# A change to a kernel

A Trainium2 kernel in raw Bass. Each change is traced through the code before it is run; then its result is given, and at the end why.

## The inputs

From the reference program:

~~~python
D_MODEL = 1024
BATCH = 1
SEQ = 256
DEPTH = 2
D_MIX = D_MODEL
SB_HEAD_DIM = 64
SB_HEADS = (D_MIX // 2) // SB_HEAD_DIM
SB_WIDTH = SB_HEADS * SB_HEAD_DIM
SB_BLOCK = 128
GLA_HEADS = 4
GLA_DV = (D_MIX // 2) // GLA_HEADS
GLA_DK = GLA_DV // 2
GLA_K_WIDTH = GLA_HEADS * GLA_DK
GLA_V_WIDTH = GLA_HEADS * GLA_DV
GLA_RANK = 16
GLA_GATE_NORM = 16.0
GLA_CHUNK = 64
D_IN_PROJ = 3 * SB_WIDTH + 2 * GLA_K_WIDTH + 2 * GLA_V_WIDTH + GLA_RANK
N_GROUPS = 4
EXPERTS_PER_GROUP = 8
TOP_K_IN_GROUP = 2
D_EXPERT = 256
N_MOD = 6
EPS = 1e-6
MIX_WIDTH = D_MODEL
LRU_WIDTH = MIX_WIDTH // 2
LRU_BLOCKS = 8
LRU_BLOCK_DIM = LRU_WIDTH // LRU_BLOCKS
CONV_WIDTH = 4
LRU_C = 8.0
N_HEADS = 8
HEAD_DIM = (MIX_WIDTH - LRU_WIDTH) // N_HEADS
N_KV = 2
Q_PER_KV = N_HEADS // N_KV
NSA_WIDTH = N_HEADS * HEAD_DIM
KV_WIDTH = N_KV * HEAD_DIM
N_BRANCHES = 3
CMP_BLOCK = 32
CMP_STRIDE = 16
SEL_BLOCK = 64
SEL_TOPN = 16
WINDOW = 512
Q_BLOCK = 128
FORCE_BONUS = 1e4
NEG = -1e30
PEER_HEADS = 8
def setup_inputs(seed=0):
    out = dict(first_inputs(seed))
    for name, value in second_inputs(seed + 1).items():
        if name != "x":
            out[name + "_2"] = value
    return out
def setup_inputs(seed=0):
    import zlib
    import numpy as np
    out = dict(_drawn_inputs(seed))
    spreads = {}
    factors = {'norm_mix': 2.733,
     'b_gk': 2.932,
     'q_gain': 8.0,
     'k_gain': 4.769,
     'gla_gain': 4.872,
     'b_router_grp': 11.707,
     'b_router_exp': 3.533,
     'lru_ba_2': 28.909,
     'lru_bx_2': 8.0,
     'cmp_pos_k_2': 30.392,
     'cmpk_b1_2': 48.414,
     'cmpk_b2_2': 64.0,
     'cmp_pos_v_2': 4.316,
     'cmpv_b1_2': 6.258,
     'cmpv_b2_2': 4.376,
     'gn_lru_g_2': 14.565,
     'gn_nsa_g_2': 15.355}
    for name, (base, spread) in spreads.items():
        noise = np.random.default_rng([zlib.crc32(name.encode()), seed]).standard_normal(out[name].shape)
        drawn = base * np.exp(spread * noise) if base else spread * noise
        out[name] = __import__('jax').numpy.asarray(drawn.astype(out[name].dtype))
    for name, factor in factors.items():
        out[name] = (out[name] * factor).astype(out[name].dtype)
    return out
~~~

## The kernel

This version passes the check below. Parts that the changes do not touch are left out, as marked.

~~~python
import itertools
import math
from contextlib import ExitStack
import numpy as np
import concourse.bass as bass
from concourse import mybir
F32 = mybir.dt.float32
U32 = mybir.dt.uint32
F32R = mybir.dt.float32r
ACT = mybir.ActivationFunctionType
ALU = mybir.AluOpType
AX = mybir.AxisListType
P = 128
D = 1024
KT = D // P
T = 256
TT = T // P
DEPTH = 2
NMOD = 6
SBH, SBD = 8, 64
GH, GDK, GDV, RANK, CHUNK = 4, 64, 128, 16, 64
NCH = T // CHUNK
NG, EPG = 4, 8
NE = NG * EPG
FE = 256
FT = FE // P
EPS = 1e-6
LT = 4
HD, NH, NKV, REP = 64, 8, 2, 4
CB, CS = 32, 16
NC = (T - CB) // CS + 1
NCP = 16
PH, PK, TOPK = 8, 128, 16
LN_EPS = 1e-5
ALPHA = (2 * DEPTH) ** 0.25
NEG = -1e30
SLOT = 1024
RING = 4
RING_AT = 32768
ARENA = RING_AT + 13824
TMW = 2 * NKV * HD + NH * 3
W1_IN, W1_OUT = 24, 8
LN_BANK = (6, 0)
W1_ORDER = [*range(16), *range(20, 24), *range(16, 20), *range(24, 32)]
ADA_FIRST, ADA_REST = 2 * KT, (NMOD - 2) * KT
ADA_RING, ADA_AT, ADA_HEAD = 6, 29440, 10
MOE_PAIRS = 3 * (NE - EPG)
MOE_RAW = 6
BIG_TILES = 2
TILES = BIG_TILES + NG - 1
SLOTS_N = TILES * P
W2_IN, W2_OUT, W2_Q = 20, 8, 16
P_ORDER = [0, 1, 4, 5, 8, 9, 6, 7, 2, 3]
W2_ORDER = [*(2 * j + q for j in P_ORDER for q in range(2)), *range(W2_IN, W2_IN + W2_OUT)]
OUT_BANK = (4, 5, 0, 1)
EARLY, EARLY_1, LATE = 36, 16, 4
GDEEP = 6
PEER_SLOTS = 2 * PK - EARLY
PEER_STEP = 4
def moe_units():
    units, turn = [], 0
    for j in range(EPG):
        for tile in range(BIG_TILES):
            units.append((turn, 0, j, tile))
        turn += 1
        if j < EPG // 2:
            for s in range(4 * j, 4 * j + 4):
                units.append((turn, 1 + s // EPG, s % EPG, BIG_TILES + s // EPG))
                turn += 1
        else:
            units.append((turn, NG - 1, 2 * (j - EPG // 2), TILES - 1))
            turn += 1
    return units
MU = moe_units()
NU = len(MU)
MU_LAST = {turn: u for u, (turn, _, _, _) in enumerate(MU)}
MU_OF = {turn: (place, e) for turn, place, e, _ in MU}
SHARED = {turn: n for n, turn in enumerate(turn for turn, (place, _) in MU_OF.items() if place == NG - 1)}
SPLIT_EXPERTS = len(MU_OF) - len(SHARED)
ADA_CALLS = [(0, 1), (0, 2), (0, 3), (0, NMOD), (1, 1), (1, 2), (1, 3), (1, NMOD)]
def split_order():
    order = [(0, 0), (0, 1), (0, 2), (1, 0), (1, 1), (1, 2)]
    for u in range(NU + 3):
        order += [(turn + 2, p) for turn, last in MU_LAST.items() for p in range(2) if u == last and turn + 2 in MU_OF]
        order += [(turn + 2, 2) for turn, last in MU_LAST.items() if u == last + 3 and turn + 2 in MU_OF]
    return order
RT_PE = {"logits": 1, "tokens": 2, "ranks": 3, "tokens_1": 4, "gather": 5, "shares": 11, "selT": 12, "out": 13}
RT_N = 16
GA_N = 6
RT_DVE = {"group": 1, "order": 2, "select": 4, "top": 5, "shares": 6, "cw": 7}
def load_order(order):
    order = list(order)
    for turn in SHARED:
        rest = [pair for pair in order if pair not in ((turn, 0), (turn, 1))]
        at = max(rest.index((turn - 2, 2)) + 1, order.index((turn, 1)) - 1)
        order = rest[:at] + [(turn, 0), (turn, 1)] + rest[at:]
    return order
LOAD_ORDER = load_order(split_order())
MOE_ORDER = [pair for pair in split_order() if pair[0] not in SHARED]
assert MOE_ORDER == [pair for pair in LOAD_ORDER if pair[0] not in SHARED]
MOE_AT = {pair: n for n, pair in enumerate(MOE_ORDER)}
assert len(MOE_ORDER) == MOE_PAIRS
def _layout(items):
    at, out = 0, {}
    for name, n in items:
        out[name] = (at, n)
        at += n
    return out, at
CST, CST_N = _layout([
    ("ident", P), ("ones", P), ("headblk", P), ("sufneg", P), ("negones", P), ("glamask", P), ("iota", P), ("anyc", TT),
])
TAB, TAB_N = _layout([("sbmask", 384), ("alibi0", NH * P), ("alibi1", NH * T), ("alibic", TT * NH * NCP)])
C1, C1_N = _layout([
    ("norm_mix", 8), ("norm_ffn", 8), ("b_ada", 48), ("b_gk", 2), ("q_gain", 1), ("k_gain", 1), ("gla_gain", 1),
])
C2, C2_N = _layout([
    ("b_in", W2_IN), ("conv_w", 16), ("conv_b", LT), ("lru_ba", LT), ("lru_bx", LT), ("lam", LT), ("gn_lru", LT),
    ("gn_nsa", LT), ("ln1_g", 8), ("ln1_b", 8), ("ln2_g", 8), ("ln2_b", 8), ("b1k", 1), ("b1v", 1), ("b2k", 1),
    ("pos_k", CB // 2), ("pos_v", CB // 2),
])
CMPW = 16 * HD
X2, X2_N = _layout([("w1k", CMPW), ("w1v", CMPW), ("w2k", 2 * HD), ("w2v", HD), ("wa", LT * P), ("wx", LT * P)])
SEMS = """x_load cst_load col_load row_load slot_done ada_used ada_acc ada_ps csilu pair_evac x_ready x_part norm_sq
norm_ss norm_rs scaled chunk_ok aux1_load glr_mm glr_ev gkz_mm gkz_ev sbv_ev gv_ev qk_sq qk_ss qk_rs qkn z_mm zm_ok
ln_ok lf_ok suf_mm arg_ok w_ok pv_mm outa_ev gl_ln gl_b gl_e1 gl_e2 gl_prod kend_mm kend_ev kv_mm states sc_mm
sc_ok o_mm o_sq o_ss o_rs grs mixb_ok rt_load rt_pe rt_dve rt_exp tok_hi tok_lo ga_hi ga_lo
st_ev mo_hi mo_lo up_mm silu_ok hh_ok tr_mm hht_hi hht_lo dn_mm ys_ev yb_hi yb_lo pair_gu pair_dn tm_load x2_load pads_zero tm_mm tm_ev xc_ok ri_mm ri_ev lam_e loga th_ok u_in sqrt_ok
ylru_ok blk_ok cmp_mm cmp_ev cc_mm cs_max cs_exp cs_ok ct_ev att_mm att_max
att_exp gvr_ok att_t att_tev nsa_mm g_sq g_ss g_rs mix2_ok ln_mu ln_c sk_load
ps_mm ps_ev pk_ci pk_ab pk_exp pk_top pk_t pk_tev pt_a pt_mm g_ev y2t z2_ok pk_ok p_ok ag_ok gelu_ok up_lo up_sum pw_ok tab_load hi_done
lo_done xs_ok y2_ev out_st""".split()
def program(nc, a, out, plan=None, dumps=None):
    plan = plan or [("mix", 0), ("moe", 0), ("mix", 1), ("moe", 1), ("nsa", 0), ("peer", 0), ("nsa", 1), ("peer", 1)]
    ctx = ExitStack()
    with ctx:
        def sb(name, shape, dt=F32):
            return ctx.enter_context(nc.sbuf_tensor(name, shape, dt))
        S = {n: ctx.enter_context(nc.semaphore(n)) for n in SEMS}
        slot_ready = [ctx.enter_context(nc.semaphore(f"slot_ready{i}")) for i in range(RING)]
        ada_ready = [ctx.enter_context(nc.semaphore(f"ada_ready{i}")) for i in range(ADA_RING)]
        raw_ready = [ctx.enter_context(nc.semaphore(f"raw_ready{i}")) for i in range(MOE_RAW)]
# ... lines 142 to 146 left out
        def rounded(name, base, at, dims):
            return nc.alloc_sbuf_tensor_at(name, [P, *dims], F32R, offset=place[base][0] + 4 * at)
        def slots(at, n):
            return arena[:, at:at + n * SLOT].rearrange("p (a b) -> p a b", b=SLOT)
# ... lines 151 to 161 left out
        csil = sb("csil", [P, KT])
        mods = sb("mods", [P, DEPTH, NMOD * KT])
        gas = sb("gas", [P, DEPTH, 2, KT])
        PS = ctx.enter_context(nc.psum_tensor("PS", [P, 8, 512], F32))
        def cc(name):
            o, n = CST[name]
            return cst[:, o:o + n]
        def c1(l, name, j=0, n=None):
            o, m = C1[name]
            return col1[:, l, o + j:o + (m if n is None else j + n)]
        def c2(l, name, j=0, n=None):
            o, m = C2[name]
            return col2[:, l, o + j:o + (m if n is None else j + n)]
# ... lines 175 to 188 left out
        ADA = area([("ring", (3, D)), ("acc", (NMOD, D))], RING_AT + 4 * SLOT)
        ADA_SLOT = [ADA["ring"][:, n] for n in range(3)] + [arena[:, ADA_AT + D * n:ADA_AT + D * n + D] for n in range(3)]
        M = area([
# ... lines 192 to 196 left out
        G = area([
# ... lines 198 to 216 left out
        E = area([("rs", (T,)), ("sq", (8, T))])
# ... lines 218 to 225 left out
        N = area([
# ... lines 227 to 240 left out
        L_ = area([("sq", (KT, T)), ("rs", (T,)), ("y", (TT, D))], 16384)
        Q = area([
# ... lines 243 to 249 left out
        GT = arena[:, 0:T * PK].rearrange("p (b t) -> p b t", t=T)
# ... lines 251 to 253 left out
        OB = hw[:, 4 * T:4 * T + GDEEP * PK].rearrange("p (a b) -> p a b", b=PK)
        OA = arena[:, RING_AT + 12288:RING_AT + 12288 + GDEEP * PK].rearrange("p (a b) -> p a b", b=PK)
# ... lines 256 to 263 left out
        def slot_base():
            at, got = 0, {}
            for k, l in plan:
                got[k, l] = at
                at += {"mix": W1_IN + W1_OUT, "moe": 0, "nsa": W2_IN + W2_OUT, "peer": W2_Q + EARLY + PEER_SLOTS}[k]
            return got, at
        BASE, _ = slot_base()
        BASE_SPLIT = {s: BASE[s] + W2_Q + EARLY for s in plan if s[0] == "peer"}
        def i_pos(i):
            return not isinstance(i, int)
        def after_split(n):
            for s, b in BASE_SPLIT.items():
                if b <= n < b + PEER_SLOTS:
                    return s
            return None
# ... lines 279 to 282 left out
        SIDX = {s: i for i, s in enumerate(plan)}
        TABS = {s: i for i, s in enumerate([s for s in plan if s[0] in ("mix", "nsa")])}
# ... lines 285 to 288 left out
        LN = {s: i for i, s in enumerate([s for s in plan if s[0] in ("nsa", "peer")])}
        def wait_x(eng, s, k):
            kind, l = plan[SIDX[s] - 1]
            if kind == "moe":
                eng.wait_ge(S["x_part"], 4 * l + k // 2 + 1)
            else:
                eng.wait_ge(S["chunk_ok"], KT * (SIDX[s] - 1) + k + 1)
        def gathered_part(n):
            if n < 2:
                return (slice(4 * n, 4 * n + 4), slice(0, T)), PS[:, 2 * n:2 * n + 2, :].rearrange("p a (b c) -> p (a b) c", c=T), None
            b = (4, 0, 2, 4)[n - 2]
            return (slice(2 * n - 4, 2 * n - 2), slice(T, SLOTS_N - P)), PS[:, b:b + 2, 0:T], PS[:, b:b + 2, T:T + P]
        def raw_sem(m):
            return raw_ready[m % MOE_RAW]
        def raw_count(l, m):
            return 16 * (2 * MOE_PAIRS // MOE_RAW * l + m // MOE_RAW + 1)
        def ada_step(n):
            part, n = divmod(n, ADA_FIRST + ADA_REST)
            if n < ADA_FIRST:
                return part, n % KT, n // KT
            return part, (n - ADA_FIRST) // 4, 2 + (n - ADA_FIRST) % 4
        def wait_slot(eng, n, i=0, per=0):
            eng.wait_ge(slot_ready[n % RING], 16 * (n // RING + 1) + 16 * per * i)
        UNITS = [(0, 0, 0), (0, 1, 0), (0, 1, 1), (1, 0, 0), (1, 1, 0), (1, 1, 1)]
        NUN = len(UNITS)
        def unit_heads(u):
            br, t, par = UNITS[u]
            return NH // (t + 1), P * (t + 1), 3 * NH * br + (NH + NH * par if t else 0)
        def unit_bank(u):
            return 4 + 2 * (u % 2)
# ... lines 319 to 337 left out
                    def weights(e, q):
                        src = ed[bass.ds(group[place] + e, 1), q] if p == 2 else eu[bass.ds(group[place] + e, 1), 2 * p + q]
                        return src.rearrange("a p n -> p (a n)")
# ... lines 341 to 358 left out
                def u(n, b, i=0, per=0):
                    src = a["u_t"][l, b] if isinstance(b, int) else a["u_t"][l, bass.ds(b, 1)].rearrange("a p n -> p (a n)")
                    load(n, src, i, per, ("peer", l))
                def v(n, b, i=0, per=0):
                    src = a["v_t"][l, :, b] if isinstance(b, int) else a["v_t"][l, :, bass.ds(b, 1)].rearrange("p a n -> p (a n)")
                    load(n, src, i, per, ("peer", l))
# ... lines 365 to 411 left out
            def ada(n0, n1):
                for n in range(n0, n1):
                    l, k, m = ada_step(n)
                    if n >= ADA_RING:
                        pool.wait_ge(S["ada_used"], n - ADA_RING + 1)
                    wk = a["w_ada"][l].rearrange("(k p) (m n) -> k m p n", p=P, n=D)
                    pool.dma_start(ADA_SLOT[n % ADA_RING], wk[k, m]).then_inc(ada_ready[n % ADA_RING], 16)
# ... lines 419 to 468 left out
        def _(act):
            A = nc.scalar.activation
            def root(s, rs, bank, eps):
                act.wait_ge(S["norm_ss"], SIDX[s] + 1)
                A(rs, PS[:, bank, 0:T], ACT.Ln, scale=1.0 / D, bias=eps)
                act.drain()
                A(rs, rs, ACT.Exp, scale=-0.5).then_inc(S["norm_rs"], 1)
# ... lines 476 to 490 left out
            def split_hi(s, n, i=0, per=0):
                m = BASE_SPLIT[s] + n
                wait_slot(act, m, i, per)
                if i_pos(i) or m >= RING:
                    act.wait_ge(S["slot_done"], m - RING + 1 + RING * per * i)
                A(w_hi[:, m % RING], ring[:, m % RING], ACT.Copy).then_inc(S["hi_done"], 1)
# ... lines 497 to 503 left out
                def evac(j):
                    act.wait_ge(S["slot_done"], n0 + 2 * j + 2)
                    A(dst[j], PS[:, (p0 + j) % 4, :].rearrange("p (a b) -> p a b", b=T), ACT.Copy).then_inc(S["pair_evac"], 1)
# ... lines 507 to 514 left out
                def weights(g):
                    act.wait_ge(S["arg_ok"], 2 * l + g + 1)
                    A(M[f"z{g}"], M[f"z{g}"], ACT.Exp).then_inc(S["w_ok"], 1)
# ... lines 518 to 578 left out
                def gathered(n):
                    act.wait_ge(S["rt_pe"], RT_N * l + RT_PE["gather"] + n)
                    at, src, plain = gathered_part(n)
                    if plain is not None:
                        A(hg_plain[:, at[0], SLOTS_N - P:SLOTS_N], plain, ACT.Copy)
                    A(hg_hi[:, at[0], at[1]], src, ACT.Copy).then_inc(S["ga_hi"], 1)
# ... lines 585 to 650 left out
            def bank_pair(b):
                return PS[:, b, :].rearrange("p (a b) -> p a b", b=T)
# ... lines 653 to 660 left out
                def evac(j):
                    act.wait_ge(S["slot_done"], n0 + 2 * j + 2)
                    for q in range(2):
                        i = 2 * P_ORDER[j] + q
                        last = A(N["p"][:, i], PS[:, j % 2, T * q:T * q + T], ACT.Identity, bias=c2(l, "b_in", i, 1))
                    last.then_inc(S["pair_evac"], 1)
# ... lines 667 to 673 left out
                def turned(u):
                    o, b = unit_heads(u)[2], unit_bank(u)
                    act.wait_ge(S["att_t"], NUN * l + u + 1)
                    A(N["pt"][:, o:o + NH], PS[:, b:b + 2, :].rearrange("p a (b c) -> p (a b) c", c=P), ACT.Copy).then_inc(S["att_tev"], 1)
                def heads_out(t):
                    act.wait_ge(S["nsa_mm"], TT * l + t + 1)
                    A(N["ynsa"][:, :, P * t:P * t + P], PS[:, t, :].rearrange("p (a b) -> p a b", b=P), ACT.Copy)
                    return A(N["sq"][:, 4:8, P * t:P * t + P], PS[:, t, :].rearrange("p (a b) -> p a b", b=P), ACT.Square)
                def rms(q, bank):
                    act.wait_ge(S["g_ss"], 2 * l + q + 1)
                    A(N["rs"][:, T * q:T * q + T], PS[:, bank, 0:T], ACT.Ln, scale=1.0 / 512, bias=LN_EPS)
                    act.drain()
                    A(N["rs"][:, T * q:T * q + T], N["rs"][:, T * q:T * q + T], ACT.Exp, scale=-0.5).then_inc(S["g_rs"], 1)
# ... lines 687 to 757 left out
                def early_gelu(e):
                    act.wait_ge(S["slot_done"], n0 + e + 1)
                    A(early[:, e], PS[:, 2 + e % 2, 0:T], ACT.Gelu_apprx_tanh).then_inc(S["gelu_ok"], 1)
# ... lines 761 to 769 left out
                def g_evac(g):
                    act.wait_ge(S["pt_mm"], T * l + 4 * g + 4)
                    A(GT[:, :, 4 * g:4 * g + 4], PS[:, 4 + g % 4, :].rearrange("p (t b) -> p b t", b=PK), ACT.Copy).then_inc(S["g_ev"], 1)
# ... lines 773 to 785 left out
                def first_hi(n):
                    act.wait_ge(S["ag_ok"], (8 + LATE) * l + 2 * n + 2)
                    split_hi(("peer", l), n)
# ... lines 789 to 824 left out
        def _(dve):
            V = nc.vector
            def ada(l, n0, n1):
                for n in range(l * (ADA_FIRST + ADA_REST) + n0, l * (ADA_FIRST + ADA_REST) + n1):
                    _, k, m = ada_step(n)
                    dve.wait_ge(ada_ready[n % ADA_RING], 16 * (n // ADA_RING + 1))
                    if k == 0:
                        V.tensor_scalar(ADA["acc"][:, m], ADA_SLOT[n % ADA_RING], csil[:, k:k + 1], None, ALU.mult).then_inc(S["ada_used"], 1)
                    else:
                        if m <= 2 or n == l * (ADA_FIRST + ADA_REST) + n0:
                            dve.drain()
                        V.scalar_tensor_tensor(ADA["acc"][:, m], ADA_SLOT[n % ADA_RING], csil[:, k:k + 1], ADA["acc"][:, m],
                                               ALU.mult, ALU.add).then_inc(S["ada_used"], 1)
                    if n - l * (ADA_FIRST + ADA_REST) + 1 in (KT, ADA_FIRST, ADA_FIRST + ADA_REST):
                        dve.drain().then_inc(S["ada_acc"], 1)
            def ada_mod(l, m0, m1, bank):
                mod, ga = mods[:, l], gas[:, l]
                dve.wait_ge(S["ada_ps"], ADA_CALLS.index((l, m1)) + 1)
                V.tensor_tensor(mod[:, KT * m0:KT * m1], PS[:, bank, KT * m0:KT * m1], c1(l, "b_ada", KT * m0, KT * (m1 - m0)), ALU.add)
                dve.drain()
                for q, name in ((0, "norm_mix"), (1, "norm_ffn")):
                    if m0 <= 3 * q + 1 < m1:
                        V.scalar_tensor_tensor(ga[:, q], mod[:, 24 * q + 8:24 * q + 16], 1.0, c1(l, name), ALU.add, ALU.mult)
                dve.drain()
            def norm(s, rs):
                dve.wait_ge(S["norm_rs"], SIDX[s] + 1)
                for k in range(KT):
                    last = V.tensor_tensor(h[:, k], x[:, k], rs, ALU.mult)
                    if SIDX[s]:
                        last.then_inc(S["scaled"], 1)
            def split_lo(s, n, i=0, per=0):
                m = BASE_SPLIT[s] + n
                dve.wait_ge(S["hi_done"], SPLIT[s] + n + 1 + RING * per * i)
                V.tensor_tensor(w_lo[:, m % RING], ring[:, m % RING], w_hi[:, m % RING].bitcast(F32), ALU.subtract)\
                    .then_inc(S["lo_done"], 1)
            def mix(l):
                s, n0, p0 = ("mix", l), BASE["mix", l], PAIR["mix", l]
                if l == 0:
# ... lines 863 to 865 left out
                    norm(s, M["rs"])
                    ada_mod(0, 0, 2, 6)
                    dve.drain().then_inc(S["scaled"], KT)
                else:
                    norm(s, M["rs"])
                rest = iter(range(ADA_FIRST, ADA_FIRST + ADA_REST))
                def ada_part(n):
                    got = list(itertools.islice(rest, n))
                    ada(l, got[0], got[-1] + 1)
                ada_part(4)
# ... lines 876 to 910 left out
                                                      M["sbmask"][:, at // 4:at // 4 + n].unsqueeze(1).to_broadcast([P, 4, n]), ALU.mult, ALU.add)
                    last.then_inc(S["zm_ok"], 1)
                def log_fail(g):
                    dve.wait_ge(S["ln_ok"], 2 * l + g + 1)
                    V.scalar_tensor_tensor(M[f"e{g}"], M[f"z{g}"], 0.0, M[f"e{g}"], ALU.max, ALU.add).then_inc(S["lf_ok"], 1)
                def argument(g):
                    b = 4 - 4 * g
                    dve.wait_ge(S["suf_mm"], 2 * l + g + 1)
                    V.tensor_tensor(M[f"z{g}"], PS[:, b:b + 3, :].rearrange("p a b -> p (a b)"), M[f"z{g}"], ALU.add).then_inc(S["arg_ok"], 1)
                dve.wait_ge(S["tab_load"], 16 * (TABS["mix", l] + 1))
                masked(0)
                ada_part(3)
                log_fail(0)
                masked(1)
                ada_part(2)
                argument(0)
                log_fail(1)
                ada_part(2)
                dve.wait_ge(S["sc_mm"], l + 1)
                V.tensor_tensor(G["sc"], PS[:, 4:6, :].rearrange("p a (b c) -> p (a b) c", c=P),
                                cc("glamask").unsqueeze(1).to_broadcast([P, 8, P]), ALU.mult).then_inc(S["sc_ok"], 1)
                argument(1)
                dve.wait_ge(S["kv_mm"], l + 1)
                st = G["st"]
                for c in range(NCH - 1):
                    for hh in range(GH):
                        o, q = GDK * (hh % 2), hh // 2
                        b, c0 = 6 - 2 * (c % 2), T * (c // 2)
                        kv = PS[o:o + GDK, b, c0 + P * q:c0 + P * q + P]
                        if c == 0:
                            last = V.tensor_copy(st[o:o + GDK, 0, hh], kv)
                        else:
                            last = V.scalar_tensor_tensor(st[o:o + GDK, c, hh], st[o:o + GDK, c - 1, hh],
                                                          G["eb"][o:o + GDK, 4 * q + c, CHUNK - 1:CHUNK], kv, ALU.mult, ALU.add)
                    if c < NCH - 2:
                        dve.drain()
                last.then_inc(S["states"], 1)
                ada_part(4)
                for g in range(2):
                    dve.wait_ge(S["pv_mm"], 2 * l + g + 1)
                    V.tensor_copy(M["mixT"][:, 2 * g:2 * g + 2], PS[:, 5 + g, :].rearrange("p (a b) -> p a b", b=T)).then_inc(S["outa_ev"], 1)
                dve.wait_ge(S["o_rs"], l + 1)
                dve.wait_ge(S["grs"], l + 1)
                o2 = M["qk"][:, 0:4]
                V.scalar_tensor_tensor(o2, o2, c1(l, "gla_gain"), M["rsq"][:, 4:8], ALU.mult, ALU.mult)
                dve.drain()
                V.tensor_tensor(M["mixT"][:, 4:8], o2, M["gr"], ALU.mult).then_inc(S["mixb_ok"], 1)
                if l == 0:
                    ada(1, 0, 4)
                ada_mod(l, 2, 3, 4)
                for j in range(4):
                    if l == 0 and j:
                        ada(1, 4 * j, 4 * j + 4)
                    if j == 2:
                        ada_mod(l, 3, NMOD, 5)
                    dve.wait_ge(S["slot_done"], n0 + W1_IN + 2 * j + 2)
                    for q in range(2):
                        k = 2 * j + q
                        last = V.scalar_tensor_tensor(x[:, k], PS[:, (p0 + 8 + j) % 4, T * q:T * q + T],
                                                      mods[:, l, 16 + k:17 + k], x[:, k], ALU.mult, ALU.add)
                    last.then_inc(S["pair_evac"], 1)
                dve.drain().then_inc(S["x_ready"], 1)
            def moe(l):
                norm(("moe", l), E["rs"])
                lg, sc = E["lg"], E["sc"]
                V.memset(lg[:, :, NG:8], NEG)
                V.memset(E["cnt"], -1.0)
                dve.wait_ge(S["rt_pe"], RT_N * l + RT_PE["logits"])
                rt = PS[:, 6, 0:TT * 64].rearrange("p (a b) -> p a b", b=64)
                V.tensor_copy(lg[:, :, 0:NG], rt[:, :, 0:NG])
                V.tensor_copy(lg[:, :, 8:8 + NE], rt[:, :, NG:NG + NE])
                dve.drain()
                for t in range(TT):
                    V.max(E["gm8"][:, t], lg[:, t, 0:8])
                dve.drain()
                for t in range(TT):
                    V.max_index(gi[:, t], E["gm8"][:, t], lg[:, t, 0:8])
                V.tensor_scalar(sc[:, :, 0:1], E["gm8"][:, :, 0:1], -1.0, None, ALU.mult)
                dve.drain()
                V.tensor_copy(E["gf"], gi[:])
                dve.drain()
                io = lambda n: cc("iota")[:, 0:n].unsqueeze(1).to_broadcast([P, TT, n])
                V.tensor_tensor(E["oh"], io(NG), E["gf"][:, :, 0:1].to_broadcast([P, TT, NG]), ALU.is_equal).then_inc(S["rt_dve"], 1)
                def token_rest(t):
                    dve.wait_ge(S["tok_hi"], TT * l + t + 1)
                    V.tensor_tensor(tok_lo[:, t], PS[:, 2 * t:2 * t + 2, :].rearrange("p a b -> p (a b)"), tok_hi[:, t].bitcast(F32),
                                    ALU.subtract).then_inc(S["tok_lo"], 1)
                token_rest(0)
                dve.wait_ge(S["rt_pe"], RT_N * l + RT_PE["ranks"])
                iota, bf, base = cc("iota"), E["bf"], E["base"]
                V.scalar_tensor_tensor(E["cnt"][:, 0:NG], iota[:, 0:NG], -0.125, PS[:, 6, 264:264 + NG], ALU.mult, ALU.add)
                dve.drain()
                V.max(E["cmax"], E["cnt"])
                dve.drain()
                V.max_index(bi[:], E["cmax"], E["cnt"])
                dve.drain()
                V.tensor_copy(bf, bi[:])
                dve.drain()
                V.tensor_scalar(first[:], bf[:, 0:NG], float(EPG), None, ALU.mult).then_inc(S["rt_dve"], 1)
                for i in range(1, NG):
                    V.tensor_scalar(base[:, i - 1], iota[:, 0:NG], bf[:, i:i + 1], float(P * (BIG_TILES + i - 1)), ALU.is_equal, ALU.mult)
                dve.drain()
                V.tensor_tensor(base[:, 0], base[:, 0], base[:, 1], ALU.add)
                dve.drain()
                V.tensor_tensor(base[:, 2], base[:, 2], base[:, 0], ALU.add)
                dve.drain()
                V.tensor_tensor(E["pr"], PS[:, 6, 256:264].rearrange("p (a b) -> p a b", b=NG),
                                base[:, 2].unsqueeze(1).to_broadcast([P, TT, NG]), ALU.add)
                dve.drain()
                V.tensor_tensor(E["pr"], E["pr"], E["oh"], ALU.mult)
                dve.drain()
                V.tensor_reduce(E["pos"], E["pr"], AX.X, ALU.add)
                dve.drain()
                for t in range(TT):
                    V.scalar_tensor_tensor(E["posm"][:, t], iota[:, 0:TILES], -float(P), E["pos"][:, t].to_broadcast([P, TILES]),
                                           ALU.mult, ALU.add)
                dve.drain()
                dve.wait_ge(S["rt_pe"], RT_N * l + RT_PE["tokens_1"])
                for t in range(TT):
                    V.tensor_tensor(sel[:, t, 0:TILES - 1], iota.unsqueeze(1).to_broadcast([P, TILES - 1, P]),
                                    E["posm"][:, t, 0:TILES - 1].unsqueeze(2).to_broadcast([P, TILES - 1, P]), ALU.is_equal)
                    V.tensor_tensor(sel[:, t, TILES - 1].rearrange("p (a b) -> p a b", b=P // 2),
                                    iota[:, 0:P // 2].unsqueeze(1).to_broadcast([P, 2, P // 2]),
                                    E["posm"][:, t, TILES - 1:TILES].unsqueeze(2).to_broadcast([P, 2, P // 2]), ALU.is_equal)\
                        .then_inc(S["rt_dve"], 1)
                token_rest(1)
                if l == 0:
                    ada_mod(1, 0, 2, 4)
                for t in range(TT):
                    ohb = E["oh"][:, t].unsqueeze(2).to_broadcast([P, NG, EPG])
                    V.tensor_tensor(E["tmp"][:, t].rearrange("p (g e) -> p g e", g=NG),
                                    lg[:, t, 8:8 + NE].rearrange("p (g e) -> p g e", g=NG), ohb, ALU.mult)
                dve.drain()
                for t in range(TT):
                    V.tensor_reduce(E["sel"][:, t], E["tmp"][:, t].rearrange("p (g e) -> p e g", g=NG), AX.X, ALU.add)
                dve.drain()
                for t in range(TT):
                    V.max(E["m8"][:, t], E["sel"][:, t])
                dve.drain()
                for t in range(TT):
                    V.max_index(ii[:, t], E["m8"][:, t], E["sel"][:, t])
                V.tensor_tensor(sc[:, :, 3:4], E["m8"][:, :, 1:2], E["m8"][:, :, 0:1], ALU.subtract)
                dve.drain()
                V.tensor_copy(E["if"], ii[:]).then_inc(S["rt_dve"], 1)
                def gathered(n):
                    dve.wait_ge(S["ga_hi"], GA_N * l + n + 1)
                    at, src, _ = gathered_part(n)
                    V.tensor_tensor(hg_lo[:, at[0], at[1]], src, hg_hi[:, at[0], at[1]].bitcast(F32), ALU.subtract).then_inc(S["ga_lo"], 1)
                def weights_lo(turn, p):
                    n = MOE_AT[turn, p]
                    for q in range(2):
                        m = 2 * n + q
                        dve.wait_ge(S["mo_hi"], 2 * MOE_PAIRS * l + m + 1)
                        hi, lo = (dn_hi[:, turn % 2, q], dn_lo[:, turn % 2, q]) if p == 2 else \
                            (gu_hi[:, turn % 2, 2 * p + q], gu_lo[:, turn % 2, 2 * p + q])
                        V.tensor_tensor(lo, raw[:, m % MOE_RAW], hi.bitcast(F32), ALU.subtract).then_inc(S["mo_lo"], 1)
                gathered(0)
                gathered(1)
                weights_lo(0, 0)
                weights_lo(0, 1)
                gathered(2)
                gathered(3)
                gathered(4)
                dve.wait_ge(S["rt_exp"], l + 1)
                V.tensor_scalar(sc[:, :, 4:5], sc[:, :, 2:3], 1.0, None, ALU.add)
                dve.drain()
                V.tensor_tensor(sc[:, :, 4:5], sc[:, :, 4:5], sc[:, :, 1:2], ALU.mult)
                dve.drain()
                V.reciprocal(sc[:, :, 5:6], sc[:, :, 4:5])
                dve.drain()
                V.tensor_tensor(sc[:, :, 6:7], sc[:, :, 5:6], sc[:, :, 2:3], ALU.mult)
                V.tensor_tensor(E["ew"], io(EPG), E["if"][:, :, 0:1].to_broadcast([P, TT, EPG]), ALU.is_equal)
                V.tensor_tensor(E["o2"], io(EPG), E["if"][:, :, 1:2].to_broadcast([P, TT, EPG]), ALU.is_equal)
                dve.drain()
                V.tensor_tensor(E["ew"], E["ew"], sc[:, :, 5:6].to_broadcast([P, TT, EPG]), ALU.mult)
                V.tensor_tensor(E["o2"], E["o2"], sc[:, :, 6:7].to_broadcast([P, TT, EPG]), ALU.mult)
                dve.drain()
                V.tensor_tensor(E["ew"], E["ew"], E["o2"], ALU.add).then_inc(S["rt_dve"], 1)
                weights_lo(0, 2)
                gathered(5)
                dve.wait_ge(S["rt_pe"], RT_N * l + RT_PE["shares"])
# ... lines 1092 to 1366 left out
                def weighted(c):
                    e = slice(4 * (c // 2) + 16 * (c % 2), 4 * (c // 2) + 16 * (c % 2) + 4)
                    V.tensor_tensor(GT[:, e], GT[:, e], early[:, e], ALU.mult).then_inc(S["ag_ok"], 1)
                def share(f, j):
                    hi, lo = pw_hi[:, j % 2], pw_lo[:, j % 2]
                    V.tensor_copy(hi, f)
                    dve.drain()
                    V.tensor_tensor(lo, f, hi.bitcast(F32), ALU.subtract).then_inc(S["pw_ok"], 1)
                def late(j):
                    e = EARLY - LATE + j
                    dve.wait_ge(S["gelu_ok"], PK * l + e + 1)
                    V.tensor_tensor(GT[:, e], GT[:, e], pb[:, j % 2], ALU.mult).then_inc(S["ag_ok"], 1)
# ... lines 1379 to 1415 left out
                    V.scalar_tensor_tensor(x[:, 2 * j:2 * j + 2], x[:, 2 * j:2 * j + 2], ALPHA,
                                           PS[:, 4 + j, :].rearrange("p (b c) -> p b c", c=T), ALU.mult, ALU.add).then_inc(S["z2_ok"], 1)
                dve.drain()
                layer_norm(l, 1)
            fns = {"mix": mix, "moe": moe, "nsa": nsa, "peer": peer}
            dve.wait_ge(S["cst_load"], 16)
            for kind, l in plan:
                fns[kind](l)
        @block.tensor
        def _(pe):
            mm = nc.tensor.matmul
            def mm3(dst, w, m, start, stop):
                mm(dst, w[0], m[0], start=start, stop=False)
                mm(dst, w[0], m[1], start=False, stop=False)
                return mm(dst, w[1], m[0], start=False, stop=stop)
            def filler(n, bank):
                for _ in range(n):
                    mm(PS[:, bank, 0:P], ident, ones, start=True, stop=True)
            def wait_split(s, m, i=0, per=0):
                pe.wait_ge(S["lo_done"], SPLIT[s] + m - BASE_SPLIT[s] + 1 + RING * per * i)
            def parts(m, c0, c1):
                return w_hi[:, m % RING, c0:c1], w_lo[:, m % RING, c0:c1]
            def ada_steps(l, m0, m1, bank):
                pe.wait_ge(S["ada_acc"], 3 * l + min(m1, 3))
                for j in range(KT * m0, KT * m1):
                    last = mm(PS[:, bank, j:j + 1], ADA["acc"][:, j // KT, P * (j % KT):P * (j % KT) + P], ones[:, 0:1], start=True, stop=True)
                    if j == KT * m1 - 1:
                        last.then_inc(S["ada_ps"], 1)
                    yield j
            def ada_cols(l, m0, m1, bank):
                for _ in ada_steps(l, m0, m1, bank):
                    pass
            def squares(s, sq, j, bank=7):
                pe.wait_ge(S["norm_sq"], 4 * SIDX[s] + j + 1)
                for k in (2 * j, 2 * j + 1):
                    last = mm(PS[:, bank, 0:T], ones, sq[:, k], start=k == 0, stop=k == KT - 1)
                if j == 3:
                    last.then_inc(S["norm_ss"], 1)
            def pairs(n0, p0, n, rhs, ready=None):
                for j in range(n):
                    if p0 + j >= 4:
                        pe.wait_ge(S["pair_evac"], p0 + j - 3)
                    for q in range(2):
                        s = n0 + 2 * j + q
                        wait_slot(pe, s)
                        for k in range(KT):
                            if ready and j + q == 0:
                                wait_x(pe, ready, k)
                            last = mm(PS[:, (p0 + j) % 4, T * q:T * q + T], ring[:, s % RING, P * k:P * k + P], rhs[:, k],
                                      start=k == 0, stop=k == KT - 1)
                        last.then_inc(S["slot_done"], 1)
                    yield j
            def mixed(l):
                n0, p0, half = BASE["mix", l] + W1_IN, PAIR["mix", l] + 8, KT // 2
                columns = itertools.chain(ada_steps(l, 2, 3, 4), ada_steps(l, 3, NMOD, 5), ada_steps(1, 0, 1, 4) if l == 0 else ())
                done = itertools.count()
                def product(j, q, k):
                    s = n0 + 2 * j + q
                    last = mm(PS[:, (p0 + j) % 4, T * q:T * q + T], ring[:, s % RING, P * k:P * k + P], M["mixT"][:, k],
                              start=k == 0 and (j > 0 or q == 0), stop=k == KT - 1, skip_group_check=True)
                    if k == KT - 1:
                        last.then_inc(S["slot_done"], 1)
                    i = next(done)
                    if i % 4 != 3 if 2 * KT <= i < 6 * KT else i % 2:
                        next(columns, None)
                for j in range(4):
                    pe.wait_ge(S["pair_evac"], p0 + j - 3)
                    for k0 in range(0, KT, half) if j == 0 else (0,):
                        if k0:
                            pe.wait_ge(S["mixb_ok"], l + 1)
                        for q in range(2):
                            if not k0:
                                wait_slot(pe, n0 + 2 * j + q)
                            for k in range(k0, k0 + half if j == 0 else KT):
                                product(j, q, k)
                    yield j
                assert next(columns, None) is None
            def token_major(n0, i0, i1):
                for i in range(i0, i1):
                    s = n0 + i
                    wait_slot(pe, s)
                    for q in range(2):
                        for t in range(TT):
                            last = mm(PS[:, 3 + 4 * t, :], h[:, 2 * i + q, P * t:P * t + P], ring[:, s % RING, 512 * q:512 * q + 512],
                                      start=i + q == 0, stop=i == 3 and q == 1)
                    last.then_inc(S["slot_done"], 1)
            def mix(l):
                s, n0, p0 = ("mix", l), BASE["mix", l], PAIR["mix", l]
                for j in range(4):
                    squares(s, M["sq"], j)
                if l == 0:
                    ada_cols(0, 0, 1, 6)
                    filler(24, 3)
                    ada_cols(0, 1, 2, 6)
                    filler(8, 3)
                pe.wait_ge(S["aux1_load"], 32 * (l + 1))
                for k in range(KT):
                    pe.wait_ge(S["chunk_ok"], KT * SIDX[s] + k + 1)
                    last = mm(PS[0:RANK, 4, 0:T], M["wglr"][:, k], h[:, k], start=k == 0, stop=k == KT - 1)
                last.then_inc(S["glr_mm"], 1)
                q_, k_, v_ = M["qkn"][:, 0:4], M["qkn"][:, 4:8], M["sbv"]
                def scores(g):
                    b = 4 - 4 * g
                    def near(par):
                        for i in (par, par + 2):
                            o, t = SBD * par, 2 * g + i // 2
                            last = mm(PS[:, b + par, T * (i // 2):T * (i // 2) + T], k_[o:o + SBD, t, 0:P], q_[o:o + SBD, t, :], start=True, stop=True)
                        return last
                    def far(par):
                        for i in (par, par + 2):
                            o, t = SBD * par, 2 * g + i // 2
                            last = mm(PS[:, b + 2, P * (2 * par + i // 2):P * (2 * par + i // 2) + P], k_[o:o + SBD, t, P:T], q_[o:o + SBD, t, P:T],
                                      start=True, stop=True)
                        return last
                    far(0).then_inc(S["z_mm"], 1)
                    near(1)
                    near(0)
                    pe.wait_ge(S["z_mm"], 2 * (2 * l + g) + 1)
# ... lines 1534 to 1587 left out
                pe.wait_ge(S["gv_ev"], l + 1)
                pe.wait_ge(S["sc_ok"], l + 1)
                for c in range(NCH - 1):
                    r0, t = CHUNK * (c % 2), c // 2
                    b, c0 = 6 - 2 * (c % 2), T * (c // 2)
                    for hh in range(GH):
                        o, q = GDK * (hh % 2), hh // 2
                        last = mm(PS[o:o + GDK, b, c0 + P * q:c0 + P * q + P],
                                  G["kend"][r0:r0 + CHUNK, 2 * t + q, o:o + GDK], M["gv"][r0:r0 + CHUNK, t, GDV * hh:GDV * hh + GDV],
                                  start=True, stop=True)
                last.then_inc(S["kv_mm"], 1)
                token_major(n0 + 20, 0, 2)
                pe.wait_ge(S["states"], l + 1)
                pe.wait_ge(S["arg_ok"], 2 * l + 2)
                for hh in range(GH):
                    o, q = GDK * (hh % 2), hh // 2
                    for t in range(TT):
                        r = 2 * hh + t
                        b, c0 = r // 4, P * (r % 4)
                        chunks = [c for c in (2 * t, 2 * t + 1) if c]
                        rs = 4 * (hh % 2) + hh // 2 * 2 + t
                        mm(PS[:, b, c0:c0 + P], M["gv"][:, t, GDV * hh:GDV * hh + GDV], G["sc"][:, rs], start=True, stop=False)
                        for c in chunks:
                            last = mm(PS[:, b, c0 + CHUNK * (c % 2):c0 + CHUNK * (c % 2) + CHUNK], G["st"][:, c - 1, hh],
                                      G["qd"][:, q, CHUNK * c:CHUNK * c + CHUNK], start=False, stop=c == chunks[-1])
                last.then_inc(S["o_mm"], 1)
                token_major(n0 + 20, 2, 4)
                pe.wait_ge(S["o_sq"], l + 1)
                for b in range(2):
                    last = mm(PS[:, 1 + b, :], ones, M["rsq"][:, 2 * b:2 * b + 2], start=True, stop=True)
                last.then_inc(S["o_ss"], 1)
                pe.wait_ge(S["sbv_ev"], l + 1)
                heads(0)
                heads(1)
                pe.wait_ge(S["outa_ev"], 2 * (l + 1))
                for j in mixed(l):
                    if j:
                        squares(("moe", l), E["sq"], j - 1)
                squares(("moe", l), E["sq"], 3)
            def scatter_first(l):
                pe.wait_ge(S["yb_lo"], (BIG_TILES + 1) * l + BIG_TILES)
                for k in range(KT):
                    dst = PS[:, k // 2, T * (k % 2):T * (k % 2) + T]
                    for tile in range(BIG_TILES):
                        for part in (yb_hi, yb_lo):
                            mm(dst, part[:, tile, P * k:P * k + P], selT[:, tile],
                               start=k % 2 == 0 and tile == 0 and part is yb_hi, stop=False, skip_group_check=True)
                    for i in range(NG - 2):
                        pe.wait_ge(S["ys_ev"], 2 * l + i + 1)
                        mm(dst, ysm[:, i, P * k:P * k + P], selT[:, BIG_TILES + i].bitcast(F32), start=False, stop=False, skip_group_check=True)
            def moe(l):
                s = ("moe", l)
                pe.wait_ge(S["rt_load"], 16 * (l + 1))
                pe.wait_ge(S["row_load"], 16)
                filler(12, 5)
                for t in range(TT):
                    mm(PS[:, 6, 64 * t:64 * t + NG + NE], ones[0:1, :], row[:, l, 0:NG + NE], start=t == 0, stop=False, skip_group_check=True)
                def turn_token(t, k):
                    return nc.tensor.transpose(PS[:, 2 * t + k // 4, P * (k % 4):P * (k % 4) + P], h[:, k, P * t:P * t + P], ident)
                for k in range(KT):
                    pe.wait_ge(S["chunk_ok"], KT * SIDX[s] + k + 1)
                    for t in range(TT):
                        last = mm(PS[:, 6, 64 * t:64 * t + NG + NE], h[:, k, P * t:P * t + P], E["wr"][:, k], start=False, stop=k == KT - 1,
                                  skip_group_check=True)
                    if k < KT - 1:
                        turn_token(0, k)
                last.then_inc(S["rt_pe"], 1)
                turn_token(0, KT - 1).then_inc(S["rt_pe"], 1)
                pe.wait_ge(S["rt_dve"], 7 * l + RT_DVE["group"])
                oh = E["oh"]
                both = oh.rearrange("p a b -> p (a b)")
                mm(PS[:, 6, 256:256 + 2 * NG], ones, both, start=True, stop=False, skip_group_check=True)
                mm(PS[:, 6, 256:256 + 2 * NG], cc("sufneg"), both, start=False, stop=False, skip_group_check=True)
                for c0 in (256 + NG, 256 + 2 * NG):
                    mm(PS[:, 6, c0:c0 + NG], ones, oh[:, 0], start=False, stop=False, skip_group_check=True)
                mm(PS[:, 6, 256 + 2 * NG:256 + 3 * NG], ones, oh[:, 1], start=False, stop=True, skip_group_check=True).then_inc(S["rt_pe"], 1)
                for k in range(KT):
                    last = turn_token(1, k)
                last.then_inc(S["rt_pe"], 1)
                if l == 0:
                    ada_cols(1, 1, 2, 4)
                filler(6, 5)
                def gather(n):
                    ks, cols = gathered_part(n)[0]
                    tiles = slice(0, BIG_TILES) if n < 2 else slice(BIG_TILES, TILES)
                    for p, part in enumerate((tok_hi, tok_lo)):
                        for t in range(TT):
                            if n == 0:
                                pe.wait_ge(S["rt_dve"], 7 * l + RT_DVE["select"] - 1 + t)
                                pe.wait_ge(S["tok_lo" if p else "tok_hi"], TT * l + t + 1)
                            for i, k in enumerate(range(ks.start, ks.stop)):
                                if n < 2:
                                    dst = PS[:, k // 2, T * (k % 2):T * (k % 2) + T]
                                else:
                                    dst = PS[:, (4, 0, 2, 4)[n - 2] + i, 0:SLOTS_N - T]
                                first_ = p == 0 and t == 0 and (n >= 2 or k % 2 == 0)
                                last = mm(dst, part[:, t, P * k:P * k + P], sel[:, t, tiles], start=first_, stop=p == 1 and t == TT - 1,
                                          skip_group_check=True)
                    last.then_inc(S["rt_pe"], 1)
                gather(0)
                gather(1)
                pe.wait_ge(S["rt_dve"], 7 * l + RT_DVE["top"])
                gather(2)
                pe.wait_ge(S["ga_lo"], GA_N * l + 1)
                gather(3)
                pe.wait_ge(S["ga_lo"], GA_N * l + 2)
                gather(4)
                filler(12, 7)
                u0 = NU * l
                def hidden_ready(u):
                    if MU[u][0] in SHARED:
                        pe.wait_ge(S["hht_hi"], u0 + u + 1)
                    else:
                        pe.wait_ge(S["hht_lo"], (NU - len(SHARED)) * l + len([v for v in MU[:u + 1] if v[0] not in SHARED]))
                for u in range(NU + 2):
                    if u < NU:
                        turn, place, e, tile = MU[u]
                        b, c0 = turn % 2, P * tile
                        if u == 0:
                            pe.wait_ge(S["ga_lo"], GA_N * l + 2)
                        elif turn in SHARED:
                            pe.wait_ge(S["pair_gu"], 16 * 8 * (len(SHARED) * l + SHARED[turn] + 1))
                        else:
                            pe.wait_ge(S["mo_lo"], 2 * (MOE_PAIRS * l + MOE_AT[turn, 1] + 1))
                        if u == 1:
                            pe.wait_ge(S["rt_dve"], 7 * l + RT_DVE["cw"])
                        if u == 2:
                            pe.wait_ge(S["ga_lo"], GA_N * (l + 1))
                        if u >= 2:
                            hidden_ready(u - 2)
                        dst = PS[:, 6 + u % 2, :].rearrange("p (a c) -> p a c", c=P)
                        if turn in SHARED:
                            for k in range(KT):
                                for i in range(2):
                                    r = slice(P // 2 * i, P // 2 * i + P // 2)
                                    last = mm(dst[r], hg_plain[:, k, c0 + r.start:c0 + r.stop], pair_up[:, i, b, :, P * k:P * k + P],
# ... lines 1724 to 1796 left out
            def nsa(l):
                n0, p0, s = BASE["nsa", l], PAIR["nsa", l], SIDX["nsa", l]
                def w(name, rows=P):
                    o, n = X2[name]
                    return N["x2"][0:rows, o:o + n]
# ... lines 1802 to 1884 left out
                def sums(q, bank):
                    pe.wait_ge(S["g_sq"], 2 * l + q + 1)
                    for t in range(LT):
                        last = mm(PS[:, bank, 0:T], ones, N["sq"][:, 4 * q + t], start=t == 0, stop=t == LT - 1)
                    last.then_inc(S["g_ss"], 1)
# ... lines 1890 to 1959 left out
                for j in range(4):
                    squares(("nsa", l), L_["sq"], j, LN_BANK[0] + 1)
                filler(9, 2)
            def peer(l):
                n0, p0, s = BASE["peer", l], PAIR["peer", l], SIDX["peer", l]
# ... lines 1965 to 2059 left out
                if l + 1 < DEPTH:
                    filler(9, 2)
            pe.wait_ge(S["cst_load"], 16)
            fns = {"mix": mix, "moe": moe, "nsa": nsa, "peer": peer}
# ... lines 2064 to 2067 left out
    def put(name, v):
        into, (o, n) = (c, CST[name]) if name in CST else (tab, TAB[name])
        into[:, o:o + n] = v.reshape(P, n)
# ... lines 2071 to 2076 left out
    before = np.where(i < j, 0.0, NEG)
# ... lines 2078 to 2092 left out
def _cols(items, table, width):
    c = np.zeros((P, DEPTH, width), np.float32)
    for name, v in items.items():
        o, n = table[name]
        c[:, :, o:o + n] = v
    return c
def _tiles(w):
    L, _, n = w.shape
    return w.reshape(L, KT, P, n // P, P).transpose(0, 3, 2, 1, 4).reshape(L, n // P, P, SLOT)
def _rows(w):
    L = w.shape[0]
    return w.reshape(L, 4, 2, P, 512).transpose(0, 1, 3, 2, 4).reshape(L, 4, P, SLOT)
def _col(v):
    return v.reshape(v.shape[0], -1, P).transpose(2, 0, 1)
def kernel(**inputs):
# ... lines 2108 to 2110 left out
    L = DEPTH
# ... lines 2112 to 2136 left out
    def fm2(w):
        t = [w[..., 0:1536]]
        for o in (1536, 1664, 1792, 2048):
            for g in range(NKV):
                t.append(dup(w[..., o + HD * g:o + HD * g + HD]))
        return np.concatenate(t, -1)
    def tm2(w):
        return np.concatenate([w[..., 1920:2048], w[..., 2176:2328]], -1)
# ... lines 2145 to 2157 left out
    def put(name, v, rows=P):
        o, n = X2[name]
        x2[:, :rows, o:o + n] = v.reshape(L, rows, n)
# ... lines 2161 to 2176 left out
    aps = {k: nc.dram_tensor(f"in_{k}", v.shape, F32, kind="ExternalInput").ap() for k, v in a.items()}
    out = nc.dram_tensor("out_fm", (P, KT, T), F32, kind="ExternalOutput").ap()
# ... lines 2179 to 2182 left out
~~~

## The check

Each version is built for the chip and then run in the instruction-level simulator with its race detector on. The run must end, and the outputs must be finite and agree with the reference within bounds. A version can fail by a data race, a semaphore race, a deadlock, NaN or inf, wrong values, a read of memory that it has not written, or a refusal by the build. The simulator fills memory that was never written with NaN and refuses most reads of bytes that still belong to an earlier tile.

## Change 1, to the kernel above

~~~diff
--- before.py
+++ after.py
@@ -77,7 +77,7 @@
 MU_OF = {turn: (place, e) for turn, place, e, _ in MU}
 SHARED = {turn: n for n, turn in enumerate(turn for turn, (place, _) in MU_OF.items() if place == NG - 1)}
 SPLIT_EXPERTS = len(MU_OF) - len(SHARED)
-ADA_CALLS = [(0, 1), (0, 2), (0, 3), (0, NMOD), (1, 1), (1, 2), (1, 3), (1, NMOD)]
+ADA_CALLS = [(0, 1), (0, 2), (0, 3), (0, 5), (1, 1), (0, NMOD), (1, 2), (1, 3), (1, 5), (1, NMOD)]
 def split_order():
     order = [(0, 0), (0, 1), (0, 2), (1, 0), (1, 1), (1, 2)]
     for u in range(NU + 3):
@@ -962,7 +962,7 @@
                     if l == 0 and j:
                         ada(1, 4 * j, 4 * j + 4)
                     if j == 2:
-                        ada_mod(l, 3, NMOD, 5)
+                        ada_mod(l, 3, 5, 5)
                     dve.wait_ge(S["slot_done"], n0 + W1_IN + 2 * j + 2)
                     for q in range(2):
                         k = 2 * j + q
@@ -1034,6 +1034,7 @@
                                     E["posm"][:, t, TILES - 1:TILES].unsqueeze(2).to_broadcast([P, 2, P // 2]), ALU.is_equal)\
                         .then_inc(S["rt_dve"], 1)
                 token_rest(1)
+                ada_mod(l, 5, NMOD, 7)
                 if l == 0:
                     ada_mod(1, 0, 2, 4)
                 for t in range(TT):
@@ -1467,7 +1468,7 @@
                     yield j
             def mixed(l):
                 n0, p0, half = BASE["mix", l] + W1_IN, PAIR["mix", l] + 8, KT // 2
-                columns = itertools.chain(ada_steps(l, 2, 3, 4), ada_steps(l, 3, NMOD, 5), ada_steps(1, 0, 1, 4) if l == 0 else ())
+                columns = itertools.chain(ada_steps(l, 2, 3, 4), ada_steps(l, 3, 5, 5), ada_steps(1, 0, 1, 4) if l == 0 else ())
                 done = itertools.count()
                 def product(j, q, k):
                     s = n0 + 2 * j + q
@@ -1476,7 +1477,7 @@
                     if k == KT - 1:
                         last.then_inc(S["slot_done"], 1)
                     i = next(done)
-                    if i % 4 != 3 if 2 * KT <= i < 6 * KT else i % 2:
+                    if i % 2:
                         next(columns, None)
                 for j in range(4):
                     pe.wait_ge(S["pair_evac"], p0 + j - 3)
@@ -1639,7 +1640,8 @@
                 s = ("moe", l)
                 pe.wait_ge(S["rt_load"], 16 * (l + 1))
                 pe.wait_ge(S["row_load"], 16)
-                filler(12, 5)
+                ada_cols(l, 5, NMOD, 7)
+                filler(2, 5)
                 for t in range(TT):
                     mm(PS[:, 6, 64 * t:64 * t + NG + NE], ones[0:1, :], row[:, l, 0:NG + NE], start=t == 0, stop=False, skip_group_check=True)
                 def turn_token(t, k):
~~~

### Trace

1. The diff, hunk by hunk.
- `ADA_CALLS` grows from 8 to 10 entries; it sets the `ada_ps` wait values.
- DVE `mix`: the call at `j == 2` becomes `ada_mod(l, 3, 5, 5)`, bank 5 columns 24:40.
- DVE `moe`: a new `ada_mod(l, 5, NMOD, 7)` after `token_rest(1)` reads bank 7 columns 40:48.
- PE `mixed`: the second generator becomes `ada_steps(l, 3, 5, 5)`.
- PE `product`: a column now goes out on every odd `i`.
- PE `moe`: `filler(12, 5)` becomes `ada_cols(l, 5, NMOD, 7)`, which writes bank 7 columns 40:48, plus `filler(2, 5)`.

2. Do the `ada_ps` numbers match the PE order? PE increments run:
- `mix(0)`: (0,1)=1 and (0,2)=2.
- `mixed(0)`: (0,3)=3, (0,5)=4, (1,1)=5.
- `moe(0)`: (0,6)=6, then `ada_cols(1, 1, 2, 4)`=7.
- `mixed(1)`: 8 and 9. `moe(1)`: 10.

The list gives index+1 as exactly these. DVE waits 2, 3, 4, 6, 7, 8, 9, 10 in its own order, so the numbering agrees.

3. Does `mixed` emit all its columns? `product` runs 64 times, with odd `i` 32 times. For l=0 the columns are 8+16+8=32, the last at i=63, so the final assert `next(columns, None) is None` holds. For l=1 there are 24, exhausted at i=47. Column 24, which raises (l,5), goes out at i=47, inside pair j=2.

4. Can DVE at `j == 2` deadlock on `ada_ps`? PE waits `pair_evac >= p0 + j - 3`; for j=3 that is p0, all from earlier pairs. PE therefore reaches i=47 without DVE's evacuation of j=2. No cycle.

5. Is chunk 4 of the modulation still ready for the norm scale? In `ada_mod(l, 3, 5, 5)`, q=1 tests `3 <= 4 < 5`, so `gas[:, l, 1]` is made from `mod[:, 32:40]`, written in the same call. Chunk 5, `mods` 40:48, arrives later in `moe`; its reader is in left-out lines of `moe`.

6. Is `acc[:, 5]` valid when PE reads it in `moe`? `ada_acc >= 3*l + 3` is raised after step 48 of the layer. Layer 1's early steps in `mix(0)` write only m=0 and 1. The acc words of chunk 5 are arena 45056 to 46080; whether some MoE load covers them is decided by layout lines left out.

7. What else lives in bank 7 when PE writes it? `def squares(s, sq, j, bank=7)` is called at the end of `mix` as `squares(("moe", l), E["sq"], 3)`, with no bank argument. It accumulates `PS[:, 7, 0:T]`, columns 0:256, and its last matmul raises `norm_ss`. ACT then does `act.wait_ge(S["norm_ss"], SIDX[s] + 1)` followed by `A(rs, PS[:, bank, 0:T], ACT.Ln, ...)`. The sums for this norm exist only in bank 7, so that is the bank to be read. Columns 40:48 lie inside 0:256.

8. What holds PE between that last square and `ada_cols(l, 5, NMOD, 7)`? PE's next waits are `rt_load >= 16*(l+1)`, `row_load >= 16` and, inside `ada_steps`, `ada_acc >= 3*l + 3`. The first two are DMA loads; the third was raised by DVE when the accumulation ended, and in l=0 `mixed` has already waited for it. None of the printed waits is on `norm_rs`. The first PE wait that follows the norm is `chunk_ok`, in the k loop after the new code. The issuing lines of the `rt_load` DMA are left out, but the load is not visibly tied to the norm's read.

9. What happens on the machine for l=0? The last square completes and `norm_ss` rises; ACT starts Ln over 256 columns of bank 7 while PE proceeds to eight one-column matmuls with `start=True` into columns 40 to 47 of the same bank, all four quadrants. Nothing orders the overwrite after the read. The Trainium skill's PSUM page says TensorE writing and ScalarE reading one bank and quadrant together raises a collision, and that the hardware does not arbitrate. Should the write win, columns 40:48 of `rs` take modulation sums in place of norm sums. The removed filler used bank 5, which ACT's norm does not read.

10. Is the late bank 7 read safe? DVE waits `ada_ps >= 6` before it; PE's `filler(12, 7)` follows `gather(2)`, which waits `rt_dve` for `top`, raised after that read on DVE. For bank 5, the last square waits `norm_sq`, presumably raised from x updates that DVE makes after its bank 5 read; the raising line is not printed.

11. Weighing: numbering, counts and progress close. The unordered pair is PE's write of bank 7 columns 40:48 against ACT's Ln read of columns 0:256 in `moe(0)`. It is present in every layer and met before any output could be compared. The forecast is a data race; wrong values would only be its consequence.

Verdict before the run: it fails with a data race (chance of passing: 5 in 100).

### Result

The version failed with a data race.

~~~text
PsumBankConflict: PSUM bank conflict (core 0): Activation READ(PS) and the earlier PE WRITE(PS) both use PSUM bank 7, partitions 0-31, and nothing orders them: the earlier instruction is PE instruction #424 and engine Activation is only synchronized with PE instructions through #422.
Prior Instruction I-12496 :  PE Matmult out=[dt.float32@PS_set+3625:[[4096, 128], [1, 1]]] in=[dt.float32@cst_set+128:[[898, 128], [1, 1]], dt.float32@arena_set+45184:[[46592, 128], [1, 128]]] start_tensor_calc=True stop_tensor_calc=True tile_size=(128, 128) tile_position=(0, 0) 
Current Instruction I-4005 : ACT Activation wait:S[norm_ss]>=2 out=[dt.float32@arena_set:[[46592, 128], [1, 256]]] in=[dt.float32@PS_set+3584:[[4096, 128], [1, 256]], 0.000001, 0.0009765625, 0] func=ActivationFunctionType.Ln 
~~~

## Trying a fix

Steps 7 to 9 found this fault. PE #422 is the last square, which `norm_ss>=2` counts; PE #424 is a modulation column written at PS+3625, inside the Ln's 256 columns of bank 7. PE lacks a wait on `norm_rs`, which ACT raises after that read.

~~~diff
--- before.py
+++ after.py
@@ -1641,4 +1641,5 @@
                 pe.wait_ge(S["rt_load"], 16 * (l + 1))
                 pe.wait_ge(S["row_load"], 16)
+                pe.wait_ge(S["norm_rs"], SIDX[s] + 1)
                 ada_cols(l, 5, NMOD, 7)
                 filler(2, 5)
~~~

`norm_rs` rises with the Exp, which follows the Ln and an `act.drain()`, so all eight columns come after the read in both layers. `SIDX[s] + 1` is the count that DVE's `norm` uses, and ACT needs only squares already issued, so no cycle forms. The remaining risk is a left-out MoE load over arena words 45056 to 46080, which PE now reads slightly later, or a left-out reader of `mods` 40:48 that comes too early. A pass is more likely than not. Chance of passing: 73 in 100.

The patched version passed the check.

The pass confirms that waiting for `norm_rs` orders the eight columns after the Ln; the patched version was not run on a chip. The patch cures the fault and keeps all of change 1, but gives up an overlap: the columns, `filler(2, 5)` and the first router matmuls now wait for the norm's Exp. Moving `ada_cols(l, 5, NMOD, 7)` below PE's existing `RT_DVE["group"]` wait would likely serve too. The left-out reader of chunk 5 stays unseen.

## Why change 1 failed

The skill's PSUM rule decides the case: a TensorE write and a ScalarE read of one bank and quadrant must not overlap. A chip can be harmed (not run): either a collision with wrong reads, or columns 40:48 of the norm sums replaced by modulation sums. Before change 1, `filler(12, 5)` stood in this place, away from bank 7, and PE's next printed write there, `filler(12, 7)`, follows waits that come after the norm.

The trace in hindsight. The forecast was right. Steps 7 to 9 decided it: the default `bank=7` of `squares`, PE's waits without `norm_rs`, and the overwrite of columns 40:48. Recounted: 32 columns for l=0 and 24 for l=1, `ada_ps` waits 2, 3, 4, 6, 7, 8, 9, 10, chunk 5 at arena 45056. The message confirms step 7's inference that the norm reads bank 7, and that no unseen wait, such as the origin of `rt_load`, orders the pair. Step 6 (what overlays chunk 5) and the `norm_sq` part of step 10 rested on left-out lines; the patched version, which keeps chunk 5 late and in bank 7, shows no fault there in the simulator.

To carry over. When matmuls are moved to another place on PE or given another PSUM bank, list who still has to read that bank in the quadrants they write, after the preceding matmul's increment, and find a PE wait that follows that read; disjoint purposes and free-looking columns do not order it.
